# A change to a kernel

A Trainium2 kernel in raw Bass. Each change is traced through the code before it is run; then its result is given, and at the end why.

## The inputs

From the reference program:

~~~python
D_MODEL = 1024
BATCH = 1
SEQ = 128
DEPTH = 1
DEC_BATCH = 1
DEC_SEQ = 256
PAST_LEN = 128
GRID_W = 64
EPS = 1e-6
N_MOD = 6
A_HEADS = 8
A_HEAD_DIM = 64
A_V_DIM = 2 * A_HEAD_DIM
A_QK_W = A_HEADS * 2 * A_HEAD_DIM
A_V_W = A_HEADS * A_V_DIM
Q_BLOCK = 128
ROPE_BASE = 10000.0
S_INNER = 2 * D_MODEL
S_HEADDIM = 64
S_HEADS = S_INNER // S_HEADDIM
S_GROUPS = 4
S_HPG = S_HEADS // S_GROUPS
S_STATE = 128
S_CONV = 3
S_CHUNK = 128
S_CONV_CH = S_INNER + 2 * S_GROUPS * S_STATE
N_EXPERTS = 16
EC_FACTOR = 2
D_FF = 2 * D_MODEL
IN_SIZES = (A_QK_W, A_QK_W, A_V_W, S_INNER, S_CONV_CH, 2 * S_HEADS, 2 * D_MODEL)
IN_SPLIT = tuple(sum(IN_SIZES[:i + 1]) for i in range(len(IN_SIZES) - 1))
IN_WIDTH = sum(IN_SIZES)
kernel_name = 'hybrid_diffattn_ssd_ec_diffusion_step'
~~~

The reference program's inputs, by name, type and shape:

~~~text
x_prompt: float32 [1, 128, 1024]
x_sample: float32 [1, 256, 1024]
cache_k: float32 [1, 1, 128, 8, 128]
cache_v: float32 [1, 1, 128, 8, 128]
state_ssd: float32 [1, 1, 2, 32, 64, 128]
c: float32 [1, 1024]
c_ctx: float32 [1024]
w_ada: float32 [1, 1024, 6144]
b_ada: float32 [1, 6144]
g_pre_mix: float32 [1, 1024]
g_post_mix: float32 [1, 1024]
g_pre_ffn: float32 [1, 1024]
g_post_ffn: float32 [1, 1024]
w_in: float32 [1, 1024, 10304]
lam_q1: float32 [1, 64]
lam_k1: float32 [1, 64]
lam_q2: float32 [1, 64]
lam_k2: float32 [1, 64]
w_subln: float32 [1, 128]
conv_w: float32 [1, 3, 3072]
conv_b: float32 [1, 3072]
dt_bias: float32 [1, 2, 32]
a_log: float32 [1, 2, 32]
d_skip: float32 [1, 32]
w_ssd_norm: float32 [1, 2048]
w_o_attn: float32 [1, 1024, 1024]
w_o_ssd: float32 [1, 2048, 1024]
w_out: float32 [1, 1024, 1024]
w_router: float32 [1, 1024, 16]
w_gate: float32 [1, 16, 1024, 2048]
w_up: float32 [1, 16, 1024, 2048]
w_down: float32 [1, 16, 2048, 1024]
~~~

## The kernel

This version passes the check below. Parts that the changes do not touch are left out, as marked.

~~~python
import math
from contextlib import ExitStack
import numpy as np
import concourse.bass as bass
from concourse import mybir
F32 = mybir.dt.float32
U32 = mybir.dt.uint32
ALU = mybir.AluOpType
ACT = mybir.ActivationFunctionType
AX = mybir.AxisListType
P = 128
NT = 3
NTOK = NT * P
D = 1024
KT = D // P
EPS = 1e-6
CW = 512
A_HEADS, A_HD, A_VD = 8, 64, 128
S_INNER, S_HEADS, S_HD, S_GROUPS, S_STATE = 2048, 32, 64, 4, 128
S_HPG = S_HEADS // S_GROUPS
NE, CAP_P, CAP_S, D_FF = 16, 16, 32, 2048
CAP = CAP_P + CAP_S
HALF = P // 2
GE = 4
# ... lines 25 to 28 left out
PAD = NTOK + 1
TOK = (0, P + 1, 2 * P + 1)
FF_SLOTS = 6
C_ID, C_TF, C_TB, C_PM, C_ON, C_COS, C_SIN, C_IO, C_SEL, C_END = 0, 128, 256, 384, 512, 640, 896, 1152, 1154, 1156
def shape_constants():
# ... lines 34 to 38 left out
    half, nf = A_HD // 2, A_HD // 4
    for d in range(P):
        if d % half < nf:
# ... lines 42 to 48 left out
    axis = (i % A_HD) // half
# ... lines 50 to 57 left out
class Count:
    def __init__(self, eng, sem):
        self.eng, self.sem, self.n = eng, sem, 0
    def do(self, ins):
        self.n += 1
        return ins.then_inc(self.sem, 1)
    def settle(self):
        self.eng.wait_ge(self.sem, self.n)
def build(nc, t_in, t_out, consts, scratch):
    ctx = ExitStack()
    with ctx:
        arena = ctx.enter_context(nc.sbuf_tensor("arena", [P, 53184], F32))
        psum = ctx.enter_context(nc.psum_tensor("psum", [P, 8, 512], F32))
        sems = {}
        def sem(name):
            if name not in sems:
                sems[name] = ctx.enter_context(nc.semaphore(name))
            return sems[name]
        def at(kib, *shape):
            n = int(np.prod(shape))
            off = int(kib * 256)
            assert off + n <= 53184, (kib, shape)
            v = arena[:, off:off + n]
            if len(shape) == 1:
                return v
            names = "abcd"[:len(shape)]
            return v.rearrange(f"p ({' '.join(names)}) -> p {' '.join(names)}",
                               **{k: s for k, s in zip(names[1:], shape[1:])})
        slots = [at(16 * s, KT, CW) for s in range(FF_SLOTS)]
        cst = at(96, C_END)
        ident, tri_f, tri_b = cst[:, C_ID:C_ID + P], cst[:, C_TF:C_TF + P], cst[:, C_TB:C_TB + P]
        perm, ones = cst[:, C_PM:C_PM + P], cst[:, C_ON:C_ON + P]
# ... lines 90 to 104 left out
        gpost = small(2 * KT, 2)
# ... lines 106 to 110 left out
        lam_in, lam_t = at(58, 4, A_HD), small(8)
# ... lines 112 to 114 left out
        h1T = at(110, KT, NTOK)
        mergedT = at(122, KT, NTOK)
# ... lines 117 to 133 left out
        st_out = at(90.75, 2, 512)
        BC = at(134, 8, PAD)
        BTM = at(146.25, NT, 512)
        oT = at(152.25, 16, NTOK)
        csT = at(152.25, 2, NT, P)
        ebuf = at(176.25, 4, S_HPG, P)
        gsT = at(192.25, KT, NTOK)
        qT = at(134, A_HEADS, NTOK)
        kT = at(146, A_HEADS, 512)
        vT = at(162, 4, D)
        oTa = at(178, A_HEADS, NTOK)
        gaT = at(190, KT, NTOK)
        k_out = at(202, D)
        rope_raw = at(64, 2, 2 * P)
        rope_tmp = at(66, 2 * P)
        ck_raw = at(67, D)
        prob = at(71, 2, 2, NTOK)
        amix = at(77, 2, NTOK)
        aT = at(80, 2, NTOK)
        o_sb = at(83, 4, P)
        o_junk = at(85, P)
        proj_tmp = at(86, 2, NTOK)
        x = at(110, NT, D)
        hT = at(122, 16, HALF)
# ... lines 158 to 174 stand in the diff
        Gt_p, Gt_s = at(164, 4, P), at(166, 4, 2 * P)
# ... lines 176 to 181 stand in the diff
        def cols(w, c, k=0):
            return w[k * D:(k + 1) * D, c:c + CW].rearrange("(k p) n -> p k n", p=P)
        chunks = []
        def add(w, c, k=0):
            chunks.append(cols(w, c, k))
        for j in range(4):
            add(w_ada, j * CW)
        add(w_in, B0)
        add(w_in, C0)
        for g in range(S_GROUPS):
            add(w_in, X0 + g * CW)
            add(w_in, Z0 + g * CW)
        for j in range(2):
            add(w_in, GS0 + j * CW)
        for j in range(2):
            for k in range(2):
                add(t_in["w_o_ssd"][0], j * CW, k)
        for c in (Q0, K0, V0, GA0):
            for j in range(2):
                add(w_in, c + j * CW)
        for j in range(4, 12):
            add(w_ada, j * CW)
        for w in ("w_o_attn", "w_out"):
            for j in range(2):
                add(t_in[w][0], j * CW)
# ... lines 207 to 215 left out
        beside_attn = {2 + 3 * n: p for n, p in enumerate(
# ... lines 217 to 219 left out
        def _(pe):
            n_p, n_x, n_w, n_t = [0], [0], [0], [0]
            AT["chunk_end"] = []
            def p_written():
                pe.wait_ge(sem("p_free"), n_p[0])
            def x_written():
                pe.wait_ge(sem("x_free"), n_x[0])
            def p_bank(k=1):
                n = n_p[0]
                n_p[0] += k
                if n + k > 4:
                    pe.wait_ge(sem("p_free"), n + k - 4)
                return psum[:, n % 4] if k == 1 else None
            def p_done(mm):
                mm.then_inc(sem("p_ready"), 1)
            def x_bank():
                n = n_x[0]
                n_x[0] += 1
                if n >= 4:
                    pe.wait_ge(sem("x_free"), n - 3)
                return psum[:, 4 + n % 4]
            def x_done(mm):
                mm.then_inc(sem("x_ready"), 1)
# ... lines 243 to 247 left out
            def chunk_used():
                AT["chunk_end"].append(("p_ready", n_p[0]))
            def cm_tile(w, ct, src=None, last=False):
                src = h1T if src is None else src
                b = p_bank()
                for k in range(KT):
                    mm = pe.matmul(b[:, 0:NTOK], w[:, k, ct * P:(ct + 1) * P], src[:, k, :],
                                   start=k == 0, stop=k == KT - 1)
                p_done(mm)
                if last:
                    chunk_used()
            def tm_tile(w, t, src=None, last=False):
                src = h1T if src is None else src
                b = p_bank()
# ... lines 262 to 264 left out
                p_done(mm)
                if last:
                    chunk_used()
            def ada():
                w = chunk()
                b = p_bank()
# ... lines 271 to 274 left out
                p_done(mm)
                chunk_used()
                ada_at.append(n_p[0])
            def ada_cm(j):
                pe.wait_ge(sem("p_free"), ada_at[j])
                b = x_bank()
# ... lines 281 to 283 left out
                x_done(mm)
# ... lines 285 to 287 left out
            def transposes(pairs):
                b = x_bank()
                at_ = 0
                for src in pairs:
                    rows, width = src.shape[0], int(np.prod(src.shape[1:]))
                    mm = pe.transpose(b[0:width, at_:at_ + rows], src, ident[0:rows, 0:rows])
                    at_ += rows
                x_done(mm)
# ... lines 296 to 317 left out
            for ts in ((0,), (1, 2)):
                b = p_bank()
                for i, t in enumerate(ts):
# ... lines 321 to 323 left out
                p_done(mm)
            AT["dt"] = n_p[0]
# ... lines 326 to 338 left out
            b = x_bank()
# ... lines 340 to 342 left out
            x_done(mm)
            b = x_bank()
            mm = pe.matmul(b[:, 0:NT * 64], ones, tmp_a[:, :, :], start=True, stop=True)
            x_done(mm)
            for d, tri in ((0, tri_f), (1, tri_b)):
                b = x_bank()
# ... lines 349 to 351 left out
                x_done(mm)
# ... lines 353 to 375 left out
            for u, (g, t) in enumerate(units):
                if t == 0:
                    pe.wait_ge(sem("t_used"), x_items[g])
                    for tt in range(NT):
                        transposes([xs[:, c, TOK[tt]:TOK[tt] + P] for c in range(4)])
# ... lines 381 to 384 left out
                b = x_bank()
                mm = pe.matmul(b[:, 0:P], BC[:, g, TOK[t]:TOK[t] + P], BC[:, 4 + g, TOK[t]:TOK[t] + P],
                               start=True, stop=True)
                x_done(mm)
                if t == 0:
                    for d in range(2):
                        pe.wait_ge(sem("xdec_ready"), 4 * g + d + 1)
                        pe.wait_ge(sem("x_free"), btm_at)
                        b = x_bank()
# ... lines 394 to 396 left out
                        x_done(mm)
                        AT.setdefault("st", []).append(n_x[0])
                if t == 1:
                    for d in range(2):
                        pe.wait_ge(sem("xdec_ready"), 4 * g + 2 + d + 1)
                        b = x_bank()
                        mm = pe.matmul(b[:, :], BTM[:, 1 + d, g * P:(g + 1) * P], xdec[:, d, :],
                                       start=True, stop=True)
                        x_done(mm)
# ... lines 406 to 411 left out
                b = x_bank()
# ... lines 413 to 417 left out
                x_done(mm)
                if t:
                    if t == 1:
                        pe.wait_ge(sem("x_free"), hT1_at)
                    for d in range(2):
                        fresh = (t == 1) == (d == 0)
                        b = x_bank()
                        mm = pe.matmul(b[:, :], BC[:, 4 + g, TOK[t]:TOK[t] + P],
                                       h0T[:, d, :] if fresh else hT1[:, d, :], start=True, stop=True)
                        x_done(mm)
            back_to_cm(len(units) - 1)
            AT["gs"] = n_p[0]
            x_written()
            for j in range(2):
                n0 = n_p[0]
                p_bank(4)
                for k2 in range(2):
                    w = chunk()
                    for ct in range(4):
                        for k in range(KT):
                            mm = pe.matmul(psum[:, (n0 + ct) % 4, 0:NTOK], w[:, k, ct * P:(ct + 1) * P],
                                           oT[:, k2 * KT + k, :], start=k2 == 0 and k == 0,
                                           stop=k2 == 1 and k == KT - 1)
                        if k2 == 1:
                            p_done(mm)
# ... lines 443 to 447 left out
            def rope(i):
                pe.wait_ge(sem("p_free"), AT["q"] + i + 1)
                b = x_bank()
                x_done(pe.matmul(b[:, 0:2 * P], perm, rope_raw[:, i % 2, :], start=True, stop=True))
            AT["q"] = n_p[0]
# ... lines 453 to 471 left out
            AT["v"] = n_p[0]
            pairs = [(h, t) for h in range(A_HEADS) for t in range(NT)]
            NA = len(pairs)
            assert n_p[0] % 2 == 0
            AT["attn"] = n_p[0]
            pe.wait_ge(sem("rope_done"), 2 * A_HEADS)
            pe.wait_ge(sem("x_free"), AT["ck"])
            pe.wait_ge(sem("p_free"), AT["v"])
# ... lines 480 to 483 left out
            def scores(i):
                h, t = pairs[i]
                k0, kn = (0, P) if t == 0 else (P, NTOK)
                n = n_p[0]
                AT.setdefault("scores", []).append(n)
                p_bank(2)
                for m in range(2):
                    r = slice(m * A_HD, (m + 1) * A_HD)
                    mm = pe.matmul(psum[:, (n + m) % 4, 0:kn], qT[r, h, t * P:(t + 1) * P],
                                   kT[r, h, k0:k0 + kn], start=True, stop=True)
                    p_done(mm)
            late = []
            scores(0)
            for i in range(NA + 5):
# ... lines 498 to 508 left out
                        ada()
                        late.append(n)
                if 2 <= i <= NA + 1:
                    h, t = pairs[i - 2]
                    pe.wait_ge(sem("a_ready"), i - 1)
                    transposes([amix[:, i % 2, c * P:(c + 1) * P] for c, _ in key_blocks(t)])
                    aT_at.append(n_x[0])
                if 3 <= i <= NA + 2:
                    h, t = pairs[i - 3]
                    pe.wait_ge(sem("x_free"), aT_at[i - 3])
                    b = x_bank()
                    kb = key_blocks(t)
                    for c, vb in kb:
                        mm = pe.matmul(b[:, 0:P], aT[:, (i - 3) % 2, c * P:(c + 1) * P],
                                       vT[:, vb, h * P:(h + 1) * P], start=c == 0, stop=c == len(kb) - 1)
                    x_done(mm)
                if i >= 5:
                    pe.wait_ge(sem("on_ready"), i - 4)
                    transposes([o_sb[:, (i - 5) % 4, :]])
            AT["attn_end"] = n_p[0]
            AT["oTa"] = n_x[0]
            x_written()
            for _ in range(2):
                w = chunk()
                for ct in range(4):
# ... lines 534 to 548 stand in the diff
                    tm_tile(w, t, src=mergedT, last=t == 2)
            spread()
            pe.wait_ge(sem("xn2_ready"), NT)
            for k in range(KT):
                transposes([xn[:, t, k * P:(k + 1) * P] for t in range(NT)])
            x_written()
            pe.wait_ge(sem("wr_in"), 16)
            b = x_bank()
            for t in range(NT):
                for k in range(KT):
                    mm = pe.matmul(b[:, t * NE:(t + 1) * NE], h2T[:, k, t * P:(t + 1) * P], wr[:, k, :],
                                   start=k == 0, stop=k == KT - 1)
# ... lines 561 to 566 stand in the diff
                x_done(pe.matmul(b[:, 0:n], ones[0:NE, :], idx_blk[0:NE, 0:n], start=True, stop=True))
            x_written()
            for k in range(KT):
                b = x_bank()
                x_done(pe.matmul(b[:, 0:NE * CAP_P], xn[:, 0, k * P:(k + 1) * P], S_p, start=True, stop=True))
                b = x_bank()
                pe.matmul(b[:, :], xn[:, 1, k * P:(k + 1) * P], S_s[:, 0, :], start=True, stop=False)
                x_done(pe.matmul(b[:, :], xn[:, 2, k * P:(k + 1) * P], S_s[:, 1, :], start=False, stop=True))
# ... lines 575 to 581 stand in the diff
                for i in range(GE):
                    pe.wait_ge(sem("xe_ready"), g * GE + (i + 1))
# ... lines 584 to 589 stand in the diff
                    for c in range(12):
                        s = (c + 2) % FF_SLOTS
                        if c == 8:
                            h_to_cm(3)
                            pe.wait_ge(sem("hT_done"), g * 16 + (4 * i + 5))
                        pe.wait_ge(sem(f"ff_slot{s}"), g * 128 + (32 * i + 16 * (c // 6 + 1)))
                        w = slots[s]
                        if c < 8:
                            j, up = c // 2, c % 2
                            bank, src, k0 = 2 * up + j % 2, xe, 0
                            if not up:
                                pe.wait_ge(sem("h_done"), g * 16 + (4 * i + j + 1))
                        else:
                            j, up = (c - 8) // 2, c % 2
                            bank, src, k0 = 5 + j, hT, KT * up
                            if not up:
                                pe.wait_ge(sem(f"d_free{j}"), g * GE + (i + 1))
                        first, last = c < 8 or not up, c < 8 or up
                        for k in range(KT):
                            for q in range(2):
                                mm = pe.matmul(psum[HALF * q:HALF * (q + 1), bank, 0:2 * P], src[:, k0 + k, :],
                                               w[:, k, 2 * P * q:2 * P * (q + 1)], start=bool(first and k == 0),
                                               stop=bool(last and k == KT - 1), tile_position=(0, HALF * q))
                        if c < 8:
                            mm.then_inc(sem("gu_ready" if up else "ff_used"), 1)
                            if up and j:
                                h_to_cm(j - 1)
# ... lines 617 to 632 stand in the diff
            for n, src in enumerate(chunks):
                if n >= 2:
                    name, value = AT["chunk_end"][n - 2]
                    sp.wait_ge(sem(name), value)
                sp.dma_start(slots[n % 2], src).then_inc(sem(f"w_in_slot{n % 2}"), 16)
            wg, wu, wd = t_in["w_gate"][0], t_in["w_up"][0], t_in["w_down"][0]
            def expert_chunk(e, c):
                w, c0, k0 = ((wg, wu)[c % 2], c // 2, 0) if c < 8 else (wd, (c - 8) // 2, c % 2)
                return w[e, k0 * D:(k0 + 1) * D, c0 * CW:(c0 + 1) * CW].rearrange("(k p) n -> p k n", p=P)
            def load(e, c):
                s = (c + 2) % FF_SLOTS
                sp.dma_start(slots[s], expert_chunk(e, c)).then_inc(sem(f"ff_slot{s}"), 16)
            def wait_used(e, c):
                if c >= 8 and c % 2:
                    sp.wait_ge(sem(f"d_ready{(c - 8) // 2}"), e + 1)
                elif c % 2:
                    sp.wait_ge(sem("gu_ready"), e * 4 + (c // 2 + 1))
                else:
                    sp.wait_ge(sem("ff_used"), e * 6 + (c // 2 + 1))
            for c in range(12):
                if c == 0:
                    sp.wait_ge(sem("ssd_over"), 1)
                if c == 2:
                    sp.wait_ge(sem("attn_over"), 1)
# ... lines 657 to 661 left out
            with sp.Fori(1, NE) as e:
# ... lines 663 to 667 left out
        def _(pool):
# ... lines 669 to 671 left out
            for i, name in enumerate(("lam_q1", "lam_k1", "lam_q2", "lam_k2")):
# ... lines 673 to 679 left out
            def store(dst, src, waits):
                pool.wait_ge(sem(waits[0]), waits[1])
                n_store[0] += 1
                pool.dma_start(dst, src).then_inc(sem("stored"), 16)
            for t in range(NT):
                power(stat[:, t:t + 1], stat[:, 4 + t:5 + t], ("ms_ready", t + 1))
            pool.wait_ge(sem("x_free"), AT["csT"])
# ... lines 687 to 708 left out
            for u, (g, t) in enumerate(units):
# ... lines 710 to 729 left out
            store(t_out["v"][0, 0].rearrange("s h d -> s (h d)"), vT[:, 0, :], ("p_free", AT["v"]))
# ... lines 731 to 747 left out
        def _(act):
            n_p, n_t, n_c = [0], [0], [0]
            use_of_conv = []
            def p_take():
                n = n_p[0]
                n_p[0] += 1
                act.wait_ge(sem("p_ready"), n + 1)
                return psum[:, n % 4]
            def p_free(ins):
                return ins.then_inc(sem("p_free"), 1)
# ... lines 758 to 761 left out
            def rows(dst, at_, src, n, s):
                act.dma_start(dst[at_:at_ + n, :], src.rearrange("(a p) -> a p", p=P)).then_inc(sem(s), 16)
# ... lines 764 to 766 left out
            for i, name in enumerate(("g_pre_mix", "g_post_mix", "g_pre_ffn", "g_post_ffn")):
# ... lines 768 to 774 left out
            act.wait_ge(sem("x_free"), 1)
            act.activation(junk1[:, 0:16], vec_a[:, 80:96], ACT.Tanh, scale=0.5).then_inc(sem("cond_t"), 1)
# ... lines 777 to 781 left out
            def ada(j):
                b = p_take()
                if j >= 2:
                    act.wait_ge(sem("x_ready"), AT["ada_x"][j - 2])
                p_free(act.activation(mod_rows[:, j % 2, :], b[:, :], ACT.Copy))
            for j in range(4):
                ada(j)
            def conv_in(i, ch):
                b = p_take()
# ... lines 791 to 793 left out
                act.activation(r[:, 1:P + 1], b[:, 0:P], ACT.Copy)
                p_free(act.activation(r[:, P + 2:PAD + 1], b[:, P:NTOK], ACT.Copy))
                act.wait_ge(sem("p_free"), n_p[0])
                act.activation(cc, r[:, 1:PAD + 1], ACT.Identity, scale=vec_b[:, 24 + ch:25 + ch],
# ... lines 798 to 803 left out
            def z_in(g, t):
                b = p_take()
                p_free(act.activation(zs2[:, g % 2, t, :], b[:, :], ACT.Copy, scale=0.5))
                return n_p[0]
            def z_tanh(g, t, n):
                act.wait_ge(sem("p_free"), n)
                t_write()
                act.activation(th, zs2[:, g % 2, t, :], ACT.Tanh).then_inc(sem("t_ready"), 1)
            def items(todo):
                prev = None
                for it in [*todo, None]:
# ... lines 815 to 821 left out
                    elif it:
                        b = p_take()
                        p_free(act.activation(gsT[:, it[1], :], b[:, 0:NTOK], ACT.Tanh, scale=0.5))
# ... lines 825 to 831 left out
            act.wait_ge(sem("x_free"), 2)
            items([("x", 4 + j, c_) for j in range(2) for c_ in range(4)])
            act.wait_ge(sem("dtp_in"), 48)
            for lo, n in ((0, 1), (1, 2)):
                b = p_take()
                p_free(act.activation(dt[:, lo:lo + n, :], b[:, 0:64 * n].rearrange("p (t h) -> p t h", h=64), ACT.Copy))
# ... lines 838 to 848 left out
            act.activation(lam_t[:, 2:4], lam_t[:, 0:2], ACT.Exp).then_inc(sem("lam_exp"), 1)
            for u, (g, t) in enumerate(units):
# ... lines 851 to 858 left out
            for i in range(KT):
                b = p_take()
# ... lines 861 to 864 left out
                p_free(act.activation(proj_tmp[:, i % 2, :], b[:, 0:NTOK], ACT.Copy, scale=0.5))
            for i in range(2 * A_HEADS):
                b = p_take()
# ... lines 868 to 872 left out
                dst = qT[:, h, 0:P] if i < A_HEADS else kT[:, h, 0:P]
                act.activation(dst, b[:, 0:P], ACT.Copy)
                p_free(act.activation(rope_raw[:, i % 2, :], b[:, P:NTOK], ACT.Copy))
            for j in range(2):
                for t in range(NT):
                    b = p_take()
                    vb = 0 if t == 0 else t + 1
                    p_free(act.activation(vT[:, vb, j * CW:(j + 1) * CW], b[:, :], ACT.Copy))
            def exps(i):
                kn = P if i % NT == 0 else NTOK
# ... lines 883 to 885 left out
                for m in range(2):
                    b = p_take()
                    p_free(act.activation(prob[:, i % 2, m, 0:kn], b[:, 0:kn], ACT.Exp, scale=A_HD ** -0.5,
                                          bias=neg_max[:, i % 2, m:m + 1], accum_out=row_sum[:, i % 2, m:m + 1]))
            exps(0)
            for i in range(A_HEADS * NT):
                if i + 1 < A_HEADS * NT:
                    exps(i + 1)
                for kind, n in beside_attn.get(i, []):
                    if kind == "ga":
                        b = p_take()
                        p_free(act.activation(gaT[:, n, :], b[:, 0:NTOK], ACT.Tanh, scale=0.5))
                    else:
                        ada(n)
            for i in range(KT):
                b = p_take()
                if i >= 2:
                    act.wait_ge(sem("merged_ready"), KT + i - 1)
                p_free(act.activation(proj_tmp[:, i % 2, :], b[:, 0:NTOK], ACT.Copy, scale=0.5))
            act.wait_ge(sem("x_free"), AT["oTa"])
            for j in range(2):
                for t in range(NT):
                    b = p_take()
                    p_free(act.activation(y[:, t, j * CW:(j + 1) * CW], b[:, :], ACT.Copy))
            act.wait_ge(sem("p_free"), n_p[0])
            act.wait_ge(sem("attn_over"), 1)
            for t in range(NT):
                act.activation(xn[:, t, :], y[:, t, :], ACT.Square, accum_out=stat[:, 32 + t:33 + t]).then_inc(sem("sq_ready"), 1)
            for t in range(NT):
                act.wait_ge(sem("xnew_ready"), t + 1)
# ... lines 916 to 921 stand in the diff
                for i in range(GE):
                    for j in range(4):
                        act.wait_ge(sem("gu_ready"), g * 16 + (4 * i + j + 1))
                        act.wait_ge(sem("h_done"), g * 16 + (4 * i + j + 1))
# ... lines 926 to 942 stand in the diff
                               accum_out=stat[:, 32 + t:33 + t]).then_inc(sem("sq_ready"), 1)
        @block.vector
        def _(dve):
            c = Count(dve, sem("dve_step"))
            n_x, n_t, n_c = [0], [0], [0]
            z_at = {}
            def x_take():
                n = n_x[0]
                n_x[0] += 1
                dve.wait_ge(sem("x_ready"), n + 1)
                return psum[:, 4 + n % 4]
            def x_free(ins):
                return ins.then_inc(sem("x_free"), 1)
            def link(ins):
                c.do(ins)
                c.settle()
            def x_settle():
                dve.wait_ge(sem("x_free"), n_x[0])
            def wide(v, n):
                return v.unsqueeze(2).broadcast_to([v.shape[0], v.shape[1], n])
            b = x_take()
            x_free(dve.tensor_copy(vec_a, b[:, 0:96]))
            b = x_take()
            dve.tensor_scalar(vec_b[:, 0:96], b[:, 0:96], 0.5, None, ALU.mult)
# ... lines 967 to 989 left out
            dve.tensor_reduce(lam_t[:, 0:2], lam_in[:, 0:4:2, :], AX.X, ALU.add).then_inc(sem("lam_dot"), 1)
# ... lines 991 to 994 left out
            def affine(dst, sc, sh, gain):
                dve.scalar_tensor_tensor(dst[:, 0:KT, :], mod[:, sc:sc + KT, :], 1.0, wide(vec_a[:, gain:gain + KT], 2),
                                         ALU.add, ALU.mult)
                link(dve.tensor_copy(dst[:, KT:2 * KT, :], mod[:, sh:sh + KT, :]))
# ... lines 999 to 1002 left out
            dve.memset(lam_t[:, 7:8], 0.0)
            def to_cm(dst, aff):
                for k in range(KT):
                    b = x_take()
                    dve.tensor_scalar(dst[:, k, 0:P], b[:, 0:P], aff[:, k, 0:1], aff[:, KT + k, 0:1], ALU.mult, ALU.add)
                    x_free(dve.tensor_scalar(dst[:, k, P:NTOK], b[:, P:NTOK], aff[:, k, 1:2], aff[:, KT + k, 1:2],
# ... lines 1009 to 1020 left out
            def conv_out(i, dst):
                dve.wait_ge(sem("t_ready"), n_t[0] + 1)
                n_t[0] += 1
                dve.scalar_tensor_tensor(dst, th[:, 0:PAD], 1.0, conv2[:, i % 2], ALU.add, ALU.mult)\
# ... lines 1025 to 1046 left out
            dve.wait_ge(sem("p_free"), AT["dt"])
# ... lines 1048 to 1076 left out
            for d in range(2):
                b = x_take()
                x_free(dve.tensor_copy(csT[0:32, d], b[0:32, 0:NTOK].rearrange("p (t l) -> p t l", l=P)))
# ... lines 1080 to 1084 left out
            link(dve.tensor_tensor(lam_t[:, 4:5], lam_t[:, 3:4], lam_t[:, 2:3], ALU.subtract))
            link(dve.tensor_scalar(lam_t[:, 4:5], lam_t[:, 4:5], LAM_INIT, None, ALU.subtract))
# ... lines 1087 to 1108 left out
            for u, (g, t) in enumerate(units):
# ... lines 1110 to 1112 left out
                if t == 0:
                    for tt in range(NT):
                        b = x_take()
                        x_free(dve.tensor_copy(xTM[:, tt, :], b[:, :]))
# ... lines 1117 to 1121 left out
                for d, tri in ((0, tri_f), (1, tri_b)):
                    last = dve.tensor_tensor(cbm[:, u % 2, d, :], b[:, 0:P], tri, ALU.mult)
# ... lines 1124 to 1140 left out
                for d in range(2):
                    n = 2 * u + d
                    dve.wait_ge(sem("e_ready"), n + 1)
                    for h in range(S_HPG):
                        e_ = ebuf[:, n % 4, h, :]
                        last = dve.scalar_tensor_tensor(e_, e_, dt[:, t, 32 * d + 8 * g + h:32 * d + 8 * g + h + 1],
# ... lines 1147 to 1154 left out
                if t == 1:
                    for d in range(2):
                        b = x_take()
                        tt = 1 + d
                        link(dve.tensor_tensor(hT1[:, d].rearrange("p (h e) -> p h e", e=S_HD),
                                               h0T[:, d].rearrange("p (h e) -> p h e", e=S_HD),
                                               wide(e_tot[:, tt, 32 * d + 8 * g:32 * d + 8 * g + 8], S_HD), ALU.mult))
# ... lines 1162 to 1185 left out
            dve.wait_ge(sem("p_free"), AT["gs"])
            x_settle()
            dve.memset(lam_t[:, 6:7], 0.0).then_inc(sem("ssd_over"), 1)
            for i in range(KT):
                dve.wait_ge(sem("p_free"), AT["gs"] + i + 1)
                dve.scalar_tensor_tensor(mergedT[:, i, :], gsT[:, i, :], 1.0, proj_tmp[:, i % 2, :],
                                         ALU.add, ALU.mult).then_inc(sem("merged_ready"), 1)
            for i in range(2 * A_HEADS):
                h = i % A_HEADS
                b = x_take()
                dst = qT[:, h, P:NTOK] if i < A_HEADS else kT[:, h, 2 * P:4 * P]
                c.do(dve.tensor_tensor(dst, rope_raw[:, i % 2, :], cos_t, ALU.mult))
# ... lines 1198 to 1200 left out
                dve.tensor_tensor(dst, dst, rope_tmp, ALU.add).then_inc(sem("rope_done"), 1)
# ... lines 1202 to 1209 left out
            keys = lambda i: P if i % NT == 0 else NTOK
            late = []
            for i in range(NA + 5):
                if i < NA:
# ... lines 1214 to 1216 left out
                    link(dve.tensor_reduce(row_max[:, i % 2, :], psum[:, b0:b0 + 2, 0:keys(i)], AX.X, ALU.max))
# ... lines 1218 to 1225 left out
                if 1 <= i <= NA:
                    j = i - 1
                    n = keys(j)
                    dve.wait_ge(sem("p_free"), AT["scores"][j] + 2)
                    link(dve.reciprocal(inv_sum[:, j % 2, :], row_sum[:, j % 2, :]))
                    c.do(dve.tensor_tensor(inv_sum[:, j % 2, 1:2], inv_sum[:, j % 2, 1:2], lam_t[:, 4:5], ALU.mult))
# ... lines 1232 to 1238 left out
                    j = i - 2
                    b = x_take()
                    x_free(dve.tensor_copy(aT[:, j % 2, 0:keys(j)], b[:, 0:keys(j)]))
                if 3 <= i <= NA + 2:
                    j = i - 3
                    b = x_take()
                    x_free(dve.tensor_copy(o_sb[:, j % 4, :], b[:, 0:P]))
                    x_settle()
                    if j:
                        dve.wait_ge(sem("oms_ready"), j)
                    dve.tensor_tensor_reduce(out=o_junk, in0=o_sb[:, j % 4, :], in1=o_sb[:, j % 4, :],
                                             scale=1.0 / A_VD, scalar=EPS, op0=ALU.mult, op1=ALU.add,
                                             accum_out=stat[:, 16 + j % 4:17 + j % 4]).then_inc(sem("oms_ready"), 1)
                if i >= 5:
                    j = i - 5
                    h, t = divmod(j, NT)
                    b = x_take()
                    x_free(dve.tensor_scalar(oTa[:, h, t * P:(t + 1) * P], b[:, 0:P], vec_b[:, 112:113], None, ALU.mult))
            x_settle()
            affine(aff2, 32, 24, 64)
            dve.tensor_tensor(gpost[:, 0:KT, :], mod[:, 16:24, :], wide(vec_a[:, 56:64], 2), ALU.mult)
            link(dve.tensor_tensor(gpost[:, KT:2 * KT, :], mod[:, 40:48, :], wide(vec_a[:, 72:80], 2), ALU.mult))
            for i in range(KT):
                dve.wait_ge(sem("p_free"), AT["attn_end"] + i + 1)
# ... lines 1263 to 1280 stand in the diff
                    dve.wait_ge(sem("sq_ready"), sq + t + 1)
                    dve.tensor_scalar(stat[:, m + t:m + t + 1], stat[:, 32 + t:33 + t], 1.0 / D, EPS, ALU.mult, ALU.add)\
                       .then_inc(sem(signal), 1)
                for t in range(NT):
                    dve.wait_ge(sem("pow_done"), pw[0] + t + 1)
                    link(dve.scalar_tensor_tensor(y[:, t, :], y[:, t, :], stat[:, r + t:r + t + 1],
                                                  Gb[:, min(t, 1), :], ALU.mult, ALU.mult))
                    dve.tensor_tensor(x[:, t, :], x[:, t, :], y[:, t, :], ALU.add).then_inc(sem(done), 1)
                pw[0] += NT
            dve.wait_ge(sem("x_again"), 32)
            residual(24, 20, "ms2_ready", "xnew_ready", 3)
            dve.wait_ge(sem("xnew_ready"), NT)
            normalise(lambda t: xn[:, t, :], lambda t: x[:, t, :], 4, 0, "ms3_ready", "xn2_ready", 6)
            to_cm(h2T, aff2)
            b = x_take()
            x_free(dve.tensor_copy(lg, b[:, 0:NT * NE].rearrange("p (t e) -> p t e", e=NE)))
            x_settle()
            link(dve.tensor_reduce(route[:, 0:NT], lg, AX.X, ALU.max))
            dve.tensor_tensor(lg, lg, wide(route[:, 0:NT], NE), ALU.subtract).then_inc(sem("lgm_ready"), 1)
            dve.wait_ge(sem("lge_ready"), 1)
            link(dve.tensor_reduce(route[:, 0:NT], lg, AX.X, ALU.add))
            link(dve.reciprocal(route[:, 0:NT], route[:, 0:NT]))
            dve.tensor_tensor(affin, lg, wide(route[:, 0:NT], NE), ALU.mult).then_inc(sem("affin_ready"), 1)
            b = x_take()
            x_free(dve.tensor_copy(affT[0:NE, :], b[0:NE, 0:NTOK]))
            x_settle()
            for lo, n, cap, o in ((0, P, CAP_P, 0), (P, 2 * P, CAP_S, CAP_P)):
                for r in range(cap // 8):
                    a_ = affT[0:NE, lo:lo + n]
                    m8 = mx8[0:NE, o + 8 * r:o + 8 * r + 8]
                    link(dve.max(m8, a_))
                    c.do(dve.max_index(idx_u[0:NE, o + 8 * r:o + 8 * r + 8], m8, a_))
# ... lines 1313 to 1318 stand in the diff
                if i:
                    dve.wait_ge(sem("x_ready"), n_x[0])
                dve.tensor_tensor(idx_blk[0:NE, 0:n].rearrange("p (e c) -> p e c", c=cap), iv,
# ... lines 1322 to 1338 stand in the diff
            for j in range(4):
# ... lines 1340 to 1357 stand in the diff
                    dve.tensor_copy(hT[:, 4 * j:4 * j + 4, :].rearrange("p (q a) s -> p a q s", a=2),
                                    psum[:, 4, 0:2 * P].rearrange("p (a q s) -> p a q s", a=2, q=2)).then_inc(sem("hT_done"), 1)
                for i in range(GE):
                    dve.tensor_copy(xe[:, :, 0:CAP], xeT[:, :, bass.ds(g * GE + i, 1), :].rearrange("p a b c -> p a (b c)"))\
                       .then_inc(sem("xe_ready"), 1)
                    for j in range(4):
                        dve.wait_ge(sem("sg_ready"), g * 16 + (4 * i + j + 1))
                        dve.tensor_tensor(h_sb[:, j % 2, :], sg[:, j % 2, :], psum[:, 2 + j % 2, 0:2 * P], ALU.mult)\
                           .then_inc(sem("h_done"), 1)
# ... lines 1367 to 1378 stand in the diff
    import numpy as _np
    import concourse.bacc as _bacc
    from concourse import mybir as _mybir
    from concourse.bass_utils import run_bass_kernel_spmd as _run
    names = ["x_prompt", "x_sample", "cache_k", "cache_v", "state_ssd", "c", "c_ctx", "w_ada", "b_ada",
             "g_pre_mix", "g_post_mix", "g_pre_ffn", "g_post_ffn", "w_in", "lam_q1", "lam_k1", "lam_q2", "lam_k2",
             "w_subln", "conv_w", "conv_b", "dt_bias", "a_log", "d_skip", "w_ssd_norm", "w_o_attn", "w_o_ssd",
             "w_out", "w_router", "w_gate", "w_up", "w_down"]
    nc = _bacc.Bacc("TRN2", target_bir_lowering=False, num_devices=1)
    arrays, t_in, t_out = {}, {}, {}
    f32 = _mybir.dt.float32
    for name in names:
        a = _np.ascontiguousarray(inputs[name])
        arrays["in_" + name] = a
        t_in[name] = nc.dram_tensor("in_" + name, a.shape, f32, kind="ExternalInput").ap()
    arrays["shape_consts"] = shape_constants()
    consts = nc.dram_tensor("shape_consts", (P, C_END), f32, kind="ExternalInput").ap()
    outs = {"xp": (1, P, D), "xs": (1, 2 * P, D), "k": (1, 1, P, A_HEADS, 2 * A_HD),
            "v": (1, 1, P, A_HEADS, A_VD), "state": (1, 1, 2, S_HEADS, S_HD, S_STATE)}
    for name, shape in outs.items():
        t_out[name] = nc.dram_tensor("out_" + name, shape, f32, kind="ExternalOutput").ap()
    scratch = nc.dram_tensor("cs_rows", (2, NT, S_HEADS, P), f32, kind="Internal").ap()
    build(nc, t_in, t_out, consts, scratch)
    r = _run(nc, [arrays], core_ids=[0])
    return tuple(r.results[0]["out_" + name] for name in outs)
~~~

## The check

Each version is built for the chip and then run in the instruction-level simulator with its race detector on. The run must end, and the outputs must be finite and agree with the reference within bounds. A version can fail by a data race, a semaphore race, a deadlock, NaN or inf, wrong values, a read of memory that it has not written, or a refusal by the build. The simulator fills memory that was never written with NaN and refuses most reads of bytes that still belong to an earlier tile.

## Change 1, to the kernel above

~~~diff
--- before.py
+++ after.py
@@ -158,17 +158,17 @@
         xe = at(126, KT, HALF)
         wr = at(128, KT, NE)
         lg, affin = at(128.5, NT, NE), at(128.75, NT, NE)
-        affT, work = at(129, NTOK), at(130.5, NTOK)
+        affT = at(129, NTOK)
         idx_u, idx_f = at(132, CAP).bitcast(U32), at(132.25, CAP)
         mx8 = at(132.5, CAP)
         y = at(134, NT, D)
         S_p, S_s = at(134, NE * CAP_P), at(135, 2, NE * CAP_S)
-        SG_p, SG_s = at(139, NE * CAP_P), at(140, 2, NE * CAP_S)
-        idx_blk = at(144, NE * CAP_S)
+        SG_s = at(139, 2, NE * CAP_S)
+        SG_p = at(143, NE, CAP_S)
         xn = at(146, NT, D)
         h2T = at(158, KT, NTOK)
+        idx_blk = at(158, NE * CAP_S)
         stage_s, stage_p = at(146, D), at(150, D)
-        y_sb = at(154, 2, 2 * P)
         h_sb = at(156, 2, 2 * P)
         sg = at(158, 2, 2 * P)
         Gs_cur, Gp_cur = at(160, 2 * P), at(161, P)
@@ -176,6 +176,7 @@
         xeT = at(170, KT, NE, CAP)
         Gb = at(199, 2, D)
         diag = at(93.5, 4, P)
+        diag2 = at(194.5, 2, 4, P)
         mod_rows = at(89.25, 2, CW)
         last_junk = at(32, D)
         w_in, w_ada = t_in["w_in"][0], t_in["w_ada"][0]
@@ -534,15 +535,12 @@
                     cm_tile(w, ct, src=oTa, last=ct == 3)
             pe.wait_ge(sem("merged_ready"), 2 * KT)
             def spread():
-                for c in range(2):
-                    for j in range(2):
-                        b = x_bank()
-                        for q in range(4):
-                            spread.n += 1
-                            pe.wait_ge(sem("diag_ready"), spread.n)
-                            mm = pe.matmul(b[:, q * P:(q + 1) * P], ones, diag[:, q, :], start=True, stop=True)
-                        x_done(mm)
-            spread.n = 0
+                for n in range(4):
+                    b = x_bank()
+                    for q in range(4):
+                        pe.wait_ge(sem("diag_ready"), 4 * n + q + 1)
+                        mm = pe.matmul(b[:, q * P:(q + 1) * P], ones, diag[:, q, :], start=True, stop=True)
+                    x_done(mm)
             for _ in range(2):
                 w = chunk()
                 for t in range(NT):
@@ -561,6 +559,12 @@
             x_done(mm)
             pe.wait_ge(sem("affin_ready"), 1)
             transposes([affin[:, t, :] for t in range(NT)])
+            for n in range(4):
+                pe.wait_ge(sem("diag2_ready"), 4 * (n + 1))
+                b = p_bank()
+                for q in range(4):
+                    mm = pe.matmul(b[:, q * P:(q + 1) * P], ones, diag2[:, n % 2, q, :], start=True, stop=True)
+                p_done(mm)
             for i, n in ((0, NE * CAP_P), (1, NE * CAP_S)):
                 pe.wait_ge(sem("idx_ready"), i + 1)
                 b = x_bank()
@@ -575,7 +579,7 @@
             pe.wait_ge(sem("SG_ready"), NT)
             for j in range(4):
                 transposes([SG_s[:, t, j * P:(j + 1) * P] for t in range(2)])
-            transposes([SG_p[:, j * HALF:(j + 1) * HALF] for j in range(4)])
+            transposes([SG_p[:, GE * j:GE * (j + 1), :].rearrange("p e c -> p (e c)") for j in range(NE // GE)])
             x_written()
             p_written()
             with pe.Fori(0, NE // GE) as g:
@@ -584,6 +588,8 @@
                     def h_to_cm(j):
                         pe.wait_ge(sem("h_done"), g * 16 + (4 * i + j + 3))
                         pe.wait_ge(sem("hT_done"), g * 16 + (4 * i + j + 1))
+                        if i == 0 and j == 0:
+                            pe.wait_ge(sem("comb_done"), g * 6 + 2)
                         for a in range(2):
                             mm = pe.transpose(psum[:, 4, a * P:(a + 1) * P], h_sb[:, j % 2, a * P:(a + 1) * P], ident)
                         mm.then_inc(sem("hT_psum"), 1)
@@ -617,16 +623,18 @@
                         else:
                             mm.then_inc(sem(f"d_ready{j}" if up else "ff_used"), 1)
                 pe.wait_ge(sem("Gcur_ready"), g + 1)
-                pe.wait_ge(sem("staged"), g * (16 * 4 * GE) + 16 * 4 * GE)
-                for n, (t, half) in enumerate([(t, half) for t in (1, 2, 0) for half in range(2)]):
+                for j in range(2):
+                    pe.wait_ge(sem(f"d_free{j}"), g * GE + (GE + 1))
+                pe.wait_ge(sem("hT_done"), g * 16 + 17)
+                for n, (t, half) in enumerate([(t, half) for t in range(NT) for half in range(2)]):
                     pe.wait_ge(sem("comb_done"), g * 6 + (n + 1))
+                    bank = (7, 4)[n % 2]
                     cols_ = slice(half * CW, (half + 1) * CW)
                     if t:
-                        mm = pe.matmul(psum[:, 7, :], Gs_cur[:, (t - 1) * P:t * P], stage_s[:, cols_], start=True, stop=True)
+                        mm = pe.matmul(psum[:, bank, :], Gs_cur[:, (t - 1) * P:t * P], stage_s[:, cols_], start=True, stop=True)
                     else:
-                        mm = pe.matmul(psum[:, 7, :], Gp_cur[0:HALF, :], stage_p[0:HALF, cols_], start=True, stop=True)
+                        mm = pe.matmul(psum[:, bank, :], Gp_cur, stage_p[:, cols_], start=True, stop=True)
                     mm.then_inc(sem("comb_ready"), 1)
-            spread()
         @block.sync
         def _(sp):
             sp.dma_start(cst, consts).then_inc(sem("const_in"), 16)
@@ -916,6 +924,19 @@
                 act.activation(xn[:, t, :], x[:, t, :], ACT.Square, accum_out=stat[:, 32 + t:33 + t]).then_inc(sem("sq_ready"), 1)
             act.wait_ge(sem("lgm_ready"), 1)
             act.activation(lg, lg, ACT.Exp).then_inc(sem("lge_ready"), 1)
+            def diagonals(n):
+                cnd, j = n // 2, n % 2
+                for q in range(4):
+                    act.activation(diag2[:, n % 2, q, :], ident, ACT.Copy,
+                                   scale=gpost[:, KT + 4 * j + q, cnd:cnd + 1]).then_inc(sem("diag2_ready"), 1)
+            diagonals(0)
+            diagonals(1)
+            n0 = n_p[0]
+            for n in range(4):
+                b = p_take()
+                p_free(act.activation(Gb[:, n // 2, (n % 2) * CW:(n % 2 + 1) * CW], b[:, :], ACT.Copy))
+                if n < 2:
+                    diagonals(n + 2)
             for j in range(2):
                 act.activation(route[:, 4 + j:5 + j], stat[:, 32 + j:33 + j], ACT.Copy).then_inc(sem(f"d_free{j}"), 1)
             with act.Fori(0, NE // GE) as g:
@@ -926,17 +947,14 @@
                         act.activation(sg[:, j % 2, :], psum[:, j % 2, 0:2 * P], ACT.Silu).then_inc(sem("sg_ready"), 1)
                     for j in range(2):
                         act.wait_ge(sem(f"d_ready{j}"), g * GE + (i + 1))
-                        if i and not j:
-                            act.wait_ge(sem("staged"), g * (64 * GE) + 64 * i)
-                        act.activation(y_sb[:, j, :], psum[:, 5 + j, 0:2 * P], ACT.Copy).then_inc(sem(f"d_free{j}"), 1)
-                    for j in range(2):
-                        act.wait_ge(sem(f"d_free{j}"), g * GE + (i + 2))
-                    for q in range(2):
-                        for dst, at_, n, lo in ((stage_p, CAP_P * i, CAP_P, 0), (stage_s, CAP_S * i, CAP_S, CAP_P)):
-                            act.dma_start(dst[at_:at_ + n, :].rearrange("s (c q n) -> s c q n", c=2, q=2)[:, :, q, :],
-                                          y_sb[HALF * q + lo:HALF * q + lo + n, :, :]).then_inc(sem("staged"), 16)
-            act.wait_ge(sem("comb_done"), 1 + 6 * (NE // GE))
+                        for q in range(2):
+                            c0 = j * CW + q * 2 * P
+                            for dst, lo in ((stage_s, 0), (stage_p, CAP_S)):
+                                cp = act.activation(dst[CAP_S * i:CAP_S * (i + 1), c0:c0 + 2 * P],
+                                                    psum[HALF * q + lo:HALF * q + lo + CAP_S, 5 + j, 0:2 * P], ACT.Copy)
+                        cp.then_inc(sem(f"d_free{j}"), 1)
             for t in range(NT):
+                act.wait_ge(sem("comb_done"), 6 * (NE // GE - 1) + 2 * (t + 2))
                 if t:
                     act.wait_ge(sem("sq_ready"), 9 + t)
                 act.activation(last_junk, y[:, t, :], ACT.Square,
@@ -1263,18 +1281,18 @@
                 tv = proj_tmp[:, i % 2, :]
                 link(dve.scalar_tensor_tensor(tv, gaT[:, i, :], 1.0, tv, ALU.add, ALU.mult))
                 dve.tensor_tensor(mergedT[:, i, :], mergedT[:, i, :], tv, ALU.add).then_inc(sem("merged_ready"), 1)
-            def spread(first):
+            def spread():
                 for cnd in range(2):
                     for j in range(2):
                         for q in range(4):
-                            dve.tensor_scalar(diag[:, q, :], ident, gpost[:, first + 4 * j + q, cnd:cnd + 1], None, ALU.mult)\
+                            dve.tensor_scalar(diag[:, q, :], ident, gpost[:, 4 * j + q, cnd:cnd + 1], None, ALU.mult)\
                                .then_inc(sem("diag_ready"), 1)
                         b = x_take()
                         x_free(dve.tensor_copy(Gb[:, cnd, j * 512:(j + 1) * 512], b[:, :]))
                 x_settle()
             dve.wait_ge(sem("merged_ready"), 2 * KT)
             dve.wait_ge(sem("stored"), 32 * S_GROUPS + 32)
-            spread(0)
+            spread()
             dve.memset(lam_t[:, 6:7], 0.0).then_inc(sem("attn_over"), 1)
             def residual(m, r, signal, done, sq):
                 for t in range(NT):
@@ -1313,6 +1331,7 @@
                     c.settle()
                     link(dve.match_replace(a_, m8, a_, -1.0))
                 link(dve.tensor_copy(idx_f[0:NE, o:o + cap], idx_u[0:NE, o:o + cap]))
+            c.do(dve.memset(SG_p[:, :, CAP_P:CAP_S], 0.0))
             for i, (cap, o) in enumerate(((CAP_P, 0), (CAP_S, CAP_P))):
                 n = NE * cap
                 iv = idx_f[0:NE, o:o + cap].unsqueeze(1).broadcast_to([NE, NE, cap])
@@ -1322,17 +1341,18 @@
                                   wide(ident[0:NE, 0:NE], cap), ALU.mult).then_inc(sem("idx_ready"), 1)
                 b = x_take()
                 for tt in range(1 + i):
-                    dst, dg = (S_s[:, tt, :], SG_s[:, tt, :]) if i else (S_p, SG_p)
+                    dst = S_s[:, tt, :] if i else S_p
+                    dg = SG_s[:, tt, :].rearrange("p (e c) -> p e c", c=cap) if i else SG_p[:, :, 0:cap]
                     last = dve.tensor_scalar(dst, b[:, 0:n], iota[:, tt:tt + 1], None, ALU.is_equal)
                     if tt == i:
                         x_free(last)
                         x_settle()
                     else:
                         link(last)
-                    dve.tensor_tensor(dg.rearrange("p (e c) -> p e c", c=cap), dst.rearrange("p (e c) -> p e c", c=cap),
+                    dve.tensor_tensor(dg, dst.rearrange("p (e c) -> p e c", c=cap),
                                       wide(affin[:, i + tt, :], cap), ALU.mult).then_inc(sem("SG_ready"), 1)
             for k in range(KT):
-                for cnd, (cap, o) in enumerate(((CAP_P, 0), (CAP_S, CAP_P))):
+                for cnd, (cap, o) in enumerate(((CAP_P, CAP_S), (CAP_S, 0))):
                     b = x_take()
                     x_free(dve.tensor_scalar(xeT[:, k, :, o:o + cap], b[:, 0:NE * cap].rearrange("p (e c) -> p e c", c=cap),
                                              aff2[:, k, cnd:cnd + 1], aff2[:, KT + k, cnd:cnd + 1], ALU.mult, ALU.add))
@@ -1340,18 +1360,19 @@
                 b = x_take()
                 x_free(dve.tensor_copy(Gt_s[:, j, :], b[:, 0:2 * P]))
             b = x_take()
-            x_free(dve.tensor_copy(Gt_p[0:HALF], b[0:HALF, :].rearrange("p (j t) -> p j t", t=P)))
+            x_free(dve.tensor_copy(Gt_p, b[:, :].rearrange("p (j t) -> p j t", t=P)))
             x_settle()
             c.do(dve.memset(xe[:, :, CAP:HALF], 0.0))
             dve.memset(y, 0.0).then_inc(sem("comb_done"), 1)
+            dve.memset(lam_t[:, 4:5], 0.0).then_inc(sem("comb_done"), 1)
             dve.memset(lam_t[:, 5:6], 0.0).then_inc(sem("h_done"), 1)
             dve.memset(lam_t[:, 6:7], 0.0).then_inc(sem("h_done"), 1)
             dve.memset(lam_t[:, 7:8], 0.0).then_inc(sem("hT_done"), 1)
-            dve.wait_ge(sem("comb_done"), 1)
+            dve.wait_ge(sem("comb_done"), 2)
             c.settle()
             with dve.Fori(0, NE // GE) as g:
                 dve.tensor_copy(Gs_cur, Gt_s[:, bass.ds(g, 1), :].rearrange("p a t -> p (a t)"))
-                dve.tensor_copy(Gp_cur[0:HALF], Gt_p[0:HALF, bass.ds(g, 1), :].rearrange("p a t -> p (a t)"))\
+                dve.tensor_copy(Gp_cur, Gt_p[:, bass.ds(g, 1), :].rearrange("p a t -> p (a t)"))\
                    .then_inc(sem("Gcur_ready"), 1)
                 def hidden_to_cm(i, j):
                     dve.wait_ge(sem("hT_psum"), g * 16 + (4 * i + j + 1))
@@ -1367,12 +1388,11 @@
                         if j:
                             hidden_to_cm(i, j - 1)
                     hidden_to_cm(i, 3)
-                for n, (t, half) in enumerate([(t, half) for t in (1, 2, 0) for half in range(2)]):
+                for n, (t, half) in enumerate([(t, half) for t in range(NT) for half in range(2)]):
                     dve.wait_ge(sem("comb_ready"), g * 6 + (n + 1))
                     acc = y[:, t, half * CW:(half + 1) * CW]
-                    dve.tensor_tensor(acc, acc, psum[:, 7, :], ALU.add).then_inc(sem("comb_done"), 1)
-            dve.wait_ge(sem("comb_done"), 1 + 6 * (NE // GE))
-            spread(KT)
+                    dve.tensor_tensor(acc, acc, psum[:, (7, 4)[n % 2], :], ALU.add).then_inc(sem("comb_done"), 1)
+            dve.wait_ge(sem("comb_done"), 2 + 6 * (NE // GE))
             residual(24, 20, "ms4_ready", "out_ready", 9)
     return nc
 def kernel(**inputs):
~~~

### Trace

**1. The diff in order.**
- Layout: `work` and `y_sb` go. SG_s is at 139, SG_p `[NE, CAP_S]` at 143, idx_blk at 158, and the new diag2 at 194.5.
- PE `spread` loses its running counter and its second call. Four diag2 matmul groups go through `p_bank`.
- SG_p transposes become 128 wide.
- `h_to_cm` gains a `comb_done` wait. The combine waits `d_free` and `hT_done`, and alternates banks 7 and 4 in order t = 0, 1, 2.
- ACT builds diag2 and Gb before the expert loop. In the loop it copies banks 5 and 6 straight into stage_s and stage_p, without DMA or `staged`. The tail waits per t.
- DVE: `spread()` runs once; SG_p padding is zeroed; prompt slots move to 32..47; Gt_p and Gp_cur use all partitions; `comb_done` starts at 2.

**2. Memory map.** SG_s is 2·512 floats, 139–143. SG_p is 512 floats, 143–145, and xn starts at 146. All of this lies inside y (134–146). Is y dead when SG_p is zeroed? DVE has waited `xnew_ready` NT, and ACT's squares of y were waited through `sq_ready`. Later `memset(y)` follows `x_settle`, after DVE has taken the banks holding the SG transposes, so PE's reads of SG are over.
idx_blk is 158–160, over h2T. PE's last h2T read is the router matmul, whose `x_done` DVE takes before writing idx_blk. The later tenant sg is written by ACT after `gu_ready`, which PE raises after its idx_blk matmuls; the Trainium skill's TensorE page has matmuls complete in program order.
diag2 is 1024 floats, 194.5–198.5. xeT ends at 170+24 = 194 and Gb begins at 199. gaT (190–202) was last read by DVE for mergedT, before `lgm_ready`, which ACT waits. Nothing printed collides.

**3. The moved gate spread.** ACT runs `diagonals(0)`, `diagonals(1)`: `diag2_ready` is 8. PE n=0 waits 4, n=1 waits 8. ACT's n=0 `p_take` waits PE's `p_done`, copies to Gb[:,0,0:512], then writes diagonals(2) over buffer 0. PE's read of buffer 0 is already finished by that `p_ready`. PE n=2 waits 12, n=3 waits 16; ACT reaches both. PE is blocked earlier on `affin_ready`, which needs `lge_ready`; ACT issues that before the diagonals, so no cycle forms.
The scale operand `gpost[:, KT + 4 * j + q, cnd:cnd + 1]` is [P,1], a per-partition scale that ACTIVATE accepts. gpost's second half is linked on DVE long before `lgm_ready`. Indices reach KT+7 = 15 of 16.
Is Gb still wanted in its old form? The first residual reads it before `xnew_ready` NT, which precedes `lgm_ready`. Is it complete for the last residual? PE's `p_written()` waits all four new `p_free` counts before the expert loop, so `comb_ready` and then DVE follow. Both engines advance `n_p` by 4, so banks agree.
The first PE `spread` waits 4n+q+1 = 1..16, matching DVE's 16 increments. Removing both second calls keeps x counts even.

**4. SG_p padding.** `c.do(dve.memset(SG_p[:, :, CAP_P:CAP_S], 0.0))` has no immediate settle. Does PE see it done? The product writes only columns 0:16 of each 32, disjoint from the memset. Then for i=1, tt=0, `link(last)` waits for every `dve_step`, the memset included, before the later `SG_ready` increments. PE waits `SG_ready` >= 3. That closes it.

**5. Slot order.** xeT gets prompt at 32:48 and samples at 0:32; xe columns 48:64 are zeroed. The hidden values of padded slots are silu(0)·0 = 0, so their down outputs are zero and finite. SG_p group j covers experts 4j..4j+3 at 32 columns each, giving Gt_p row 32i+s. stage_p row 32i+s takes PSUM partition 64q+32+s: s below 16 is a prompt slot, the rest zero. Samples: Gt_s row 32i+s against PSUM 64q+s. Both match. PE writes four 128-column blocks, 512 columns, and DVE copies all 128 partitions.

**6. ACT copies.** Source starts are 0, 32, 64, 96; destination starts 0, 32, 64, 96; each is 32 partitions, fp32, PSUM to SBUF. These are aligned quadrant moves. Columns c0 = 512j+256q match weights column 256q of chunk j. `cp` is the last of four copies for that j, and ScalarE is strict FIFO, so `d_free` covers the rest.
First write over xn: `d_ready` comes from PE after all xn matmuls. Next group: ACT's i=0 write waits `d_ready` >= 4(g+1)+1, raised by PE only after group g's combine matmuls have read the stages.

**7. Combine counts.** `d_free` starts at 1 and gains 4 per group: after g=0 it is 5, and PE waits 4g+5. After g=3 it is 17, wait 17. Each d_free increment follows stage writes, so all 128 rows are present. `hT_done` starts at 1, gains 16: wait 16g+17 meets exactly the last hT copy, freeing bank 4.
`comb_done` starts at 2. At g=0: n=0 waits 1, n=1 waits 2, n=2 waits 3, meaning add 0 done, so bank 7 is free; n=3 waits 4, add 1 done, bank 4 free; n=5 waits 6, add 3 done. At g=1, n=0 waits 7, so adds 0..4 are done and bank 7's last use (n=4) is finished.
Bank 4 in g=1: could `h_to_cm(0)` overwrite it before add 5 reads it? It waits `g * 6 + 2` = 8 = 2+6 adds. Good; later h_to_cm calls follow in PE order. At g=0 the wait is 2, met by the two memsets. DVE's adds do not need the next group's PE work, so there is no deadlock.

**8. DVE accumulation.** Add n now follows only adds up to n−2 through PE. Its own y slice was written six adds earlier, so that read is ordered. The initial y memset is waited by `comb_done` >= 2. Gp_cur is rewritten only after six `comb_ready`, so PE's reads are past. lam_t column 4 has its printed readers on DVE in attention, well before.

**9. Tail.** ACT t=0 waits 18+4 = 22. Group 3's first two adds, both halves of t=0, bring `comb_done` to 2+18+2 = 22. t=1 waits 24, t=2 waits 26, the final total. Could DVE scale y while ACT squares it? `residual` waits `sq_ready` 10..12 first. last_junk at 32 lies in slot 2, chunks 0 and 6; PE's uses for the last expert precede the combine. DVE's final wait is 26 as well.

**10. Weighing.** No fault was found. Hidden lines might name `work`, but no printed line does: `match_replace` works in place. The riskiest access is the combine's use of bank 4, shared with the hidden transposes; `hT_done` g·16+17 closes one side and `comb_done` g·6+2 the other. The forecast is a pass, with small room left for an operand rule of the builder.

Verdict before the run: it passes the check (chance of passing: 88 in 100).

### Result

The version passed the check.

## Why change 1 passed

A near version deadlocked:

~~~text
DeadlockException: Deadlock detected!
simulate(): machine quiescent with 13 timeline(s) still parked — deadlock:
  The program has branches, so an instruction said to be still to come may never run.
  Core 0: ACT is stuck at I-4698 (EventSemaphore, just before kernel.py:960): comb_done (Sem142) is 26 and must be >= 28. Everything found on this core that adds to it has run; DVE I-6983 (TensorTensor, kernel.py:1394) is the last in program order.
  Core 0: PL is stuck at I-3778 (TensorTensor, kernel.py:687): ms4_ready (Sem171) is 2 and must be >= 3. DVE I-6992 (TensorScalarPtr, kernel.py:1300) would add 1, but DVE is stuck at it.
  Core 0: DVE is stuck at I-6992 (Tens
~~~

From that version to this one:

~~~diff
--- before.py
+++ after.py
@@ -955,5 +955,5 @@
                         cp.then_inc(sem(f"d_free{j}"), 1)
             for t in range(NT):
-                act.wait_ge(sem("comb_done"), 6 * (NE // GE) - 2 + 2 * (t + 1))
+                act.wait_ge(sem("comb_done"), 6 * (NE // GE - 1) + 2 * (t + 2))
                 if t:
                     act.wait_ge(sem("sq_ready"), 9 + t)
~~~

The tail of the ACT program waits on `comb_done`, whose total is fixed. The two memsets before the expert loop add 2, and four groups of six adds bring 24 more, 26 in all. The passing line `6 * (NE // GE - 1) + 2 * (t + 2)` gives 22, 24 and 26. With the combine now in order t = 0, 1, 2, these are the counts at which token tile 0, 1 and 2 of `y` has received its last group's two adds.

The near version's `6 * (NE // GE) - 2 + 2 * (t + 1)` gives 24, 26 and 28. The message shows ACT stuck with `comb_done` at 26 needing 28, and every increment found for it already run. Without ACT's third square, DVE cannot issue the third `ms4_ready` increment, so Pool waits at 2 for 3. The rule comes from the code and the message: a wait above the sum of all increments never ends.

The other tight place is bank 4, now shared by the hidden transposes and the odd combine steps. `hT_done` at `g * 16 + 17` waits for the last copy out of the bank. `comb_done` at `g * 6 + 2` holds the next group's first transpose until all earlier adds are done. Removing either wait was not run.

The trace in hindsight. The forecast was right. Step 9 decided it: it counted 22, 24 and 26 for the tail and matched the last to the final total, which is exactly where the near version asked for 28. Step 7 supplied the start value of 2 and the per-group counts, and its bank 7 and bank 4 values recount correctly. Step 10 named bank 4 as the riskiest access; the near run tests the tail wait instead. Its remark on `work` rested on left-out lines. The pass settles for the simulator the builder doubt about operands and the doubt about `work`; it says nothing about the chip.

To carry over. When a change moves a semaphore's starting value or splits one final wait into per-tile waits, add up every increment and check that the last wait equals that total and that each earlier one matches the order in which the tiles finish.
